# A change to a kernel

A Trainium2 kernel in Tile for eight cores. Each change is traced through the code before it is run; then its result is given, and at the end why.

## The inputs

From the reference program:

~~~python
D_MODEL = 2048
BATCH = 1
SEQ = 256
DEPTH = 1
GRID_W = 64
N_DIFF_HEADS = 8
DIFF_QK_DIM = 64
DIFF_V_DIM = 2 * DIFF_QK_DIM
DIFF_QK_COLS = N_DIFF_HEADS * 2 * DIFF_QK_DIM
DIFF_WIDTH = N_DIFF_HEADS * DIFF_V_DIM
Q_BLOCK = 128
N_NA_HEADS = 8
NA_HEAD_DIM = 128
NA_WIDTH = N_NA_HEADS * NA_HEAD_DIM
NA_KR_MAX = 8
NA_KC = 16
NA_SPAN = 2 * NA_KC
IN_COLS = 2 * DIFF_QK_COLS + DIFF_WIDTH + 3 * NA_WIDTH + 2 * D_MODEL
D_FF = 5632
CONV_W = 3
LN_EPS = 1e-5
RMS_EPS = 1e-5
DEEPNORM_ALPHA = (2.0 * DEPTH) ** 0.25
DEEPNORM_BETA = (8.0 * DEPTH) ** -0.25
kernel_name = "hybrid_diffattn_natten_convffn_deepnorm"
_drawn_inputs = setup_float32
def setup_float32(seed: int = 0) -> dict:
    key = jax.random.key(0)
    ks = jax.random.split(key, 21)
    f32 = jnp.float32
    n = lambda k, shape, s: jax.random.normal(k, shape, f32) * s
    L = DEPTH
    return {
        "x": jax.random.normal(ks[0], (BATCH, SEQ, D_MODEL), f32),
        "w_in": n(ks[1], (L, D_MODEL, IN_COLS), D_MODEL ** -0.5),
        "b_in": n(ks[2], (L, IN_COLS), 0.02),
        "lam_q1": n(ks[3], (L, DIFF_QK_DIM), 0.1),
        "lam_k1": n(ks[4], (L, DIFF_QK_DIM), 0.1),
        "lam_q2": n(ks[5], (L, DIFF_QK_DIM), 0.1),
        "lam_k2": n(ks[6], (L, DIFF_QK_DIM), 0.1),
        "subln_g": 1.0 + n(ks[7], (L, DIFF_V_DIM), 0.02),
        "rpb": n(ks[8], (L, N_NA_HEADS, 2 * NA_KR_MAX - 1, 2 * NA_KC - 1), 0.02),
        "w_branch_a": n(ks[9], (L, DIFF_WIDTH, D_MODEL), DIFF_WIDTH ** -0.5),
        "w_branch_b": n(ks[10], (L, NA_WIDTH, D_MODEL), NA_WIDTH ** -0.5),
        "w_out": n(ks[11], (L, D_MODEL, D_MODEL), DEEPNORM_BETA * D_MODEL ** -0.5),
        "ln1_g": 1.0 + n(ks[12], (L, D_MODEL), 0.02),
        "ln1_b": n(ks[13], (L, D_MODEL), 0.02),
        "w_up": n(ks[14], (L, D_MODEL, 2 * D_FF), D_MODEL ** -0.5),
        "conv_w": n(ks[15], (L, CONV_W, 2 * D_FF), CONV_W ** -0.5),
        "conv_b": n(ks[16], (L, 2 * D_FF), 0.02),
        "w_down": n(ks[17], (L, D_FF, D_MODEL), DEEPNORM_BETA * D_FF ** -0.5),
        "ln2_g": 1.0 + n(ks[18], (L, D_MODEL), 0.02),
        "ln2_b": n(ks[19], (L, D_MODEL), 0.02),
    }
def setup_float32(seed=0):
    import zlib
    import numpy as np
    out = dict(_drawn_inputs(seed))
    spreads = {}
    factors = {'lam_q1': 8.0,
     'lam_k1': 6.632,
     'lam_q2': 34.297,
     'lam_k2': 3.084,
     'subln_g': 8.0,
     'rpb': 64.0,
     'ln1_g': 2.77,
     'conv_b': 6.401,
     'ln2_g': 8.067,
     'ln2_b': 8.287,
     'ln1_b': 6.197}
    for name, (base, spread) in spreads.items():
        noise = np.random.default_rng([zlib.crc32(name.encode()), seed]).standard_normal(out[name].shape)
        drawn = base * np.exp(spread * noise) if base else spread * noise
        out[name] = __import__('jax').numpy.asarray(drawn.astype(out[name].dtype))
    for name, factor in factors.items():
        out[name] = (out[name] * factor).astype(out[name].dtype)
    return out
def setup_inputs():
    return {k: jnp.asarray(v).astype(jnp.bfloat16) for k, v in setup_float32(0).items()}
~~~

## The kernel

This version passes the check below.

~~~python
import contextlib
import math
import ml_dtypes
import numpy as np
import concourse.bass as bass
import concourse.tile as tile
from concourse import mybir
F32 = mybir.dt.float32
BF16 = mybir.dt.bfloat16
ACT = mybir.ActivationFunctionType
ALU = mybir.AluOpType
AX = mybir.AxisListType
ALL = ("core_a", "core_b", "hbm")
ALPHA = 2.0 ** 0.25
LAMBDA_INIT = 0.8 - 0.6 * math.exp(0.0)
EPS = 1e-5
SEGS = ((0, 128), (128, 128))
DEPTH = 3
ENGINES = {
    mybir.EngineType.PE,
    mybir.EngineType.DVE,
    mybir.EngineType.Activation,
    mybir.EngineType.Pool,
    mybir.EngineType.SP,
}
GROUPS = [list(range(8))]
def input_shard_spec():
    return {
        "ln1_g": (None, ALL),
        "ln1_b": (None, ALL),
        "w_branch_a": (None, None, ALL),
        "w_branch_b": (None, None, ALL),
        "w_out": (None, None, ALL),
        "w_down": (None, None, ALL),
        "ln2_g": (None, ALL),
        "ln2_b": (None, ALL),
    }
P_SLOPE, P_QSCALE, P_LAM, P_RMS, P_GAIN, P_GAIN1 = 0, 2, 4, 5, 6, 7
def _consts():
    p = np.arange(128)
    ident = np.eye(128)
    q = np.arange(256).reshape(2, 128)
    k = np.arange(256)
    alib = -np.abs(q[:, :, None] - k[None, None, :]).transpose(1, 0, 2).reshape(128, 512)
    c = p % 64
    kc = k % 64
    start = np.clip(c - 8, 0, 48)
    valid = (kc[None, :] >= start[:, None]) & (kc[None, :] < start[:, None] + 16)
    mask = np.where(valid, 0.0, -1e30)
    flip = np.zeros((128, 128))
    for rr in range(2):
        for j in range(64):
            flip[rr * 64 + j, rr * 64 + 63 - j] = 1.0
    tables = np.stack(
        [np.concatenate([alib, 0 * flip], axis=1), np.concatenate([mask, mask, flip], axis=1)]
    )
    par = np.zeros((8, 128, 8))
    for r in range(8):
        kind, i = r % 2, r // 2
        if kind == 0:
            par[r, :, P_SLOPE] = 2.0 ** -(2 * i + 1)
            par[r, :, P_SLOPE + 1] = 2.0 ** -(2 * i + 2)
            par[r, 0:64, P_QSCALE] = 0.125
            par[r, 64:128, P_QSCALE + 1] = 0.125
            par[r, :, P_LAM] = 1.0
            par[r, :, P_RMS] = -0.5
            par[r, :, P_GAIN] = 1.0 - LAMBDA_INIT
        else:
            par[r, :, P_SLOPE : P_SLOPE + 2] = 1.0
            par[r, :, P_QSCALE] = 128.0 ** -0.5
            par[r, :, P_GAIN1] = 1.0
    return ident, tables, par
def kernel(tc: tile.TileContext, ins: dict, outs: list) -> None:
    with tc.manual_schedule(engines=ENGINES):
        _kernel(tc, ins, outs)
def _kernel(tc, ins, outs):
    nc = tc.nc
    out = outs[0]
    PE, V, S, P = nc.tensor, nc.vector, nc.scalar, nc.gpsimd
    def flat(name, offset, ap):
        t = ins[name]
        base = t[tuple(slice(None) for _ in t.shape)]
        return bass.AP(base.tensor, base.offset + offset, ap)
    ident_np, tables_np, par_np = _consts()
    ident_d = nc.inline_tensor(ident_np.astype(ml_dtypes.bfloat16), name="c_ident")
    tables_d = nc.inline_tensor(tables_np.astype(ml_dtypes.bfloat16), name="c_tables")
    par_d = nc.inline_tensor(par_np.astype(np.float32), name="c_par")
    with (
        tc.sbuf_pool(name="sb", bufs=1) as sb,
        tc.psum_pool(name="pp", bufs=8) as pp,
    ):
        early_cm = tc.sbuf_pool(name="early", bufs=1)
        early = early_cm.__enter__()
        def ps(shape, dtype=F32):
            return pp.tile(shape, dtype, tag="ps", name="ps")
        def mm(o, w, r, start, stop):
            PE.matmul(o, w, r, start=start, stop=stop, skip_group_check=True)
        xT = sb.tile([128, 16, 256], BF16, name="xT")
        oh_all = [sb.tile([128, 8, 256], BF16, name=f"oh_all{h}") for h in range(2)]
        y_all = [sb.tile([128, 8, 2, 128], BF16, name=f"y_all{s}") for s in range(2)]
        u_all = sb.tile([128, 2, 8, 2, 129], BF16, name="u_all")
        st_all = sb.tile([8, 2, 2, 256], BF16, name="st_all")
        g_all = sb.tile([128, 5, 8, 256], BF16, name="g_all")
        gt_all = sb.tile([128, 4, 256], BF16, name="gt_all")
        s2_all = [sb.tile([128, 8, 6], F32, name=f"s2_all{s}") for s in range(2)]
        o_all = [sb.tile([128, 8, 256], BF16, name=f"o_all{s}") for s in range(2)]
        ident = sb.tile([128, 128], BF16, name="ident")
        wq = early.tile([128, 16, 256], BF16, name="wq")
        wk_ = early.tile([128, 16, 256], BF16, name="wk_")
        wv = early.tile([128, 16, 256], BF16, name="wv")
        wg = early.tile([128, 2, 16, 256], BF16, name="wg")
        cst = early.tile([128, 640], BF16, name="cst")
        stg = early.tile([8, 128], BF16, name="stg")
        sts = early.tile([5, 128], BF16, name="sts")
        stc = early.tile([128, 128], BF16, name="stc")
        vec = sb.tile([128, 8], F32, name="vec")
        lvec = sb.tile([128, 5], F32, name="lvec")
        cvec = sb.tile([128, 44], F32, name="cvec")
        wa = sb.tile([128, 8, 256], BF16, name="wa")
        wb = sb.tile([128, 8, 256], BF16, name="wb")
        wo = sb.tile([128, 16, 256], BF16, name="wo")
        wu = sb.tile([128, 16, 1472], BF16, name="wu")
        par = sb.tile([128, 8], F32, name="par")
        bv = early.tile([1, 256], BF16, name="bv")
        lamv = early.tile([128, 4, 64], BF16, name="lamv")
        rel = early.tile([128, 2, 2, 256], BF16, name="rel")
        g2 = sb.tile([128, 256], BF16, name="g2")
        b2 = sb.tile([128, 256], BF16, name="b2")
        def mat(name):
            return ins[name][0]
        queue = []
        def load(dst, src, depth=None, after=None):
            i = nc.sync.dma_start(out=dst, in_=src)
            waits = [] if after is None else [after]
            if depth is not None and len(queue) >= depth:
                waits.append(queue[-depth])
            for w in waits:
                tc.add_manual_dep(
                    i.ins, w.ins.name,
                    mybir.DependencyInfo(mybir.DependencyClass.Sync, mybir.DependencyReason.DATA),
                    reason="loads give way to exchanges",
                )
            queue.append(i)
        ones = sb.tile([128, 128], BF16, name="ones")
        onesm = sb.tile([8, 128], BF16, name="onesm")
        epst = sb.tile([128, 1], F32, name="epst")
        onet = sb.tile([128, 1], F32, name="onet")
        xot = sb.tile([128, 2, 256], BF16, name="xot")
        def body(cc, stack):
            sems = list(cc.sems)
            def bcast(dst, src, pat, **how):
                s = sems.pop(0)
                n = cc.remote_dma_broadcast_einops(dst, src, remote_sem=s, repeat=pat, **how)
                cc.wait_inc(s, n, acquire=[dst])
            xf = wg[:, 0].rearrange("p k c -> p (k c)").rearrange("p (t c) -> p t c", t=2)
            x2 = ins["x"][0].rearrange("(t p) c -> p t c", p=128)
            def load_x(c, eng):
                eng.dma_start(out=xf[:, :, c * 512 : (c + 1) * 512], in_=x2[:, :, c * 512 : (c + 1) * 512])
            load_x(0, S)
            S.dma_start(out=ident[:], in_=ident_d[:, :])
            load_x(1, S)
            pid = nc.partition_id()
            kind, pair = pid & 1, pid >> 1
            col0 = kind * 3072 + pair * 256
            S.preload_act_table_set("natural_log_exp_and_others")
            P.memset(stc[:], 0.0)
            V.memset(ones[:], 1.0)
            V.memset(xot[:], 0.0)
            V.memset(onesm[:], 1.0 / 2048.0)
            V.memset(epst[:], EPS)
            V.memset(onet[:], 1.0)
            bi = ins["b_in"]
            w2 = mat("w_in").rearrange("(k p) c -> p k c", p=128)
            def load_qkv(dst, g, ks, after=None):
                for k in ks:
                    load(dst[:, k : k + 4, :], w2[:, k : k + 4, bass.ds(col0 + g * 1024, 256)], after=after)
            def load_gate(g):
                for k in range(0, 16, 4):
                    load(wg[:, g, k : k + 4, :], w2[:, k : k + 4, bass.ds(pid * 256 + 6144 + 2048 * g, 256)])
            load_qkv(wq, 0, (0,))
            load_x(2, nc.sync)
            load_qkv(wq, 0, (4,))
            load_x(3, nc.sync)
            load_qkv(wq, 0, (8, 12))
            for g in range(2):
                P.dma_start(
                    out=stg[2 * g : 2 * g + 2, :],
                    in_=bi[0, bass.ds(col0 + g * 1024, 256)].rearrange("(m c) -> m c", c=128),
                )
            for g in range(2):
                P.dma_start(
                    out=stg[4 + 2 * g : 6 + 2 * g, :],
                    in_=bi[0, bass.ds(pid * 256 + 6144 + 2048 * g, 256)].rearrange("(m c) -> m c", c=128),
                )
            P.dma_start(out=par[:], in_=par_d[bass.ds(pid, 1), :, :].rearrange("o p f -> p (o f)"))
            warm = ps([128, 2, 256])
            for _ in range(6):
                mm(warm[:], ones[:], xot[:], True, True)
            def turn_x(c):
                for half in range(2):
                    px = ps([128, 2, 256], BF16)
                    k0 = 4 * c + 2 * half
                    for k in range(2):
                        for t in range(2):
                            PE.transpose(
                                px[:, k, t * 128 : (t + 1) * 128], xf[:, t, (k0 + k) * 128 : (k0 + k + 1) * 128], ident[:]
                            )
                    (V.tensor_copy, S.copy)[half](xT[:, k0 : k0 + 2, :], px[:])
            P.dma_start(out=sts[0:1, :], in_=ins["subln_g"][0:1, :])
            for j, n in enumerate(("ln1_g", "ln1_b")):
                P.dma_start(out=sts[1 + 2 * j : 3 + 2 * j, :], in_=ins[n][0, :].rearrange("(m c) -> m c", c=128))
            P.dma_start(out=bv[:], in_=bi[0:1, bass.ds(col0 + 2048, 256)])
            for i, n in enumerate(("lam_q1", "lam_k1", "lam_q2", "lam_k2")):
                P.dma_start(out=lamv[:, i, :], in_=flat(n, 0, [[0, 128], [1, 64]]))
            for t in range(4):
                src = ins["conv_w"][0, t, :] if t < 3 else ins["conv_b"][0, :]
                src = src.rearrange("(g c) -> g c", c=5632)
                for g in range(2):
                    P.dma_start(
                        out=stc[11 * t + 5 * g : 11 * t + 5 * g + 5, :],
                        in_=src[g, bass.ds(pid * 704, 640)].rearrange("(i c) -> i c", c=128),
                    )
                    P.dma_start(
                        out=stc[11 * t + 10 : 11 * t + 11, 64 * g : 64 * g + 64],
                        in_=src[g : g + 1, bass.ds(pid * 704 + 640, 64)],
                    )
            P.dma_start(out=g2[:], in_=flat("ln2_g", 0, [[0, 128], [1, 256]]))
            P.dma_start(out=b2[:], in_=flat("ln2_b", 0, [[0, 128], [1, 256]]))
            load_qkv(wk_, 1, range(0, 16, 4))
            load(cst[:], tables_d[bass.ds(kind, 1), :, :].rearrange("o p f -> p (o f)"))
            for h in range(2):
                for t in range(2):
                    for rr in range(2):
                        nc.sync.dma_start(
                            out=rel[rr * 64 : (rr + 1) * 64, h, t, :].rearrange("p (r c) -> p r c", r=4),
                            in_=flat(
                                "rpb", pair * 930 + (h * 465 + (7 - 2 * t - rr) * 31 - 48), [[1, 64], [31, 4], [1, 64]]
                            ),
                        )
                load_qkv(wv, 2, (0, 4) if h == 0 else (8, 12))
            def load_to(dst, n, ks, after=None):
                src = mat(n).rearrange("(k p) c -> p k c", p=128)
                for k in ks:
                    load(dst[:, k : k + 4], src[:, k : k + 4], DEPTH, after)
            wup = mat("w_up").rearrange("(k p) (g c) -> p k g c", p=128, c=5632)
            up_parts = {
                "g0": (0, 0, 256, 0, 4), "v0": (1, 0, 256, 768, 4),
                "g1": (0, 256, 448, 256, 2), "v1": (1, 256, 448, 1024, 2),
            }
            chunks = [(part, k) for part in up_parts for k in range(0, 16, up_parts[part][4])]
            def load_up(n, after, depth=DEPTH):
                for _ in range(min(n, len(chunks))):
                    part, k = chunks.pop(0)
                    g, c0, c1, d0, kk = up_parts[part]
                    load(
                        wu[:, k : k + kk, d0 : d0 + c1], wup[:, k : k + kk, g, bass.ds(pid * 704 + c0, c1)], depth, after
                    )
            tmp_cm = tc.sbuf_pool(name="tmp", bufs=1, reuse_waits="tile")
            tmp = tmp_cm.__enter__()
            def v1(r):
                return vec[:, r : r + 1]
            def qk_mm(pq, w, order):
                for k in order:
                    for h in range(2):
                        mm(pq[:, h, :], w[:, k, h * 128 : (h + 1) * 128], xT[:, k, :], k == 0 and h == 0, k == 15)
            pq = ps([128, 2, 256])
            turn_x(0)
            turn_x(1)
            for c in range(4):
                qk_mm(pq, wq, range(4 * c, 4 * c + 4))
                if c < 2:
                    turn_x(c + 2)
            load_gate(0)
            load_gate(1)
            nc.sync.dma_start(out=xot[:], in_=xT[:, bass.ds(pid * 2, 2), :])
            load_to(wa, "w_branch_a", (0, 4))
            load_to(wb, "w_branch_b", (0, 4))
            load_to(wo, "w_out", (0,))
            pk = [ps([128, 256]) for _ in range(2)]
            for k in range(16):
                mm(pk[0][:], wk_[:, k, 0:128], xT[:, k, :], k == 0, k == 15)
            pvec = ps([128, 8], BF16)
            PE.transpose(pvec[:], stg[:], ident[0:8, 0:8])
            V.tensor_copy(vec[:], pvec[:])
            qz = tmp.tile([128, 2, 2, 256], BF16, name="qz")
            bq1 = tmp.tile([128, 2], F32, name="bq1")
            V.tensor_scalar(bq1[:], vec[:, 0:2], par[:, P_QSCALE + 1 : P_QSCALE + 2], None, ALU.mult)
            for h in range(2):
                V.tensor_scalar(qz[:, h, 0, :], pq[:, h, :], v1(h), par[:, P_QSCALE : P_QSCALE + 1], ALU.add, ALU.mult)
            for h in range(2):
                S.activation(
                    qz[:, h, 1, :], pq[:, h, :], ACT.Identity, bias=bq1[:, h : h + 1],
                    scale=par[:, P_QSCALE + 1 : P_QSCALE + 2],
                )
            slid = tmp.tile([128, 2, 128], BF16, name="slid")
            for h in range(2):
                V.tensor_scalar(slid[:, h, :], ident[:], par[:, P_SLOPE + h : P_SLOPE + h + 1], None, ALU.mult)
            lprod = tmp.tile([128, 2, 64], F32, name="lprod")
            V.tensor_tensor(lprod[:], lamv[:, 0::2, :], lamv[:, 1::2, :], ALU.mult)
            ldot = tmp.tile([128, 2], F32, name="ldot")
            V.tensor_reduce(ldot[:], lprod[:], AX.X, ALU.add)
            lexp = tmp.tile([128, 2], F32, name="lexp")
            S.activation(lexp[:], ldot[:], ACT.Exp)
            nlam = tmp.tile([128, 1], F32, name="nlam")
            V.tensor_scalar(nlam[:], lexp[:, 1:2], lexp[:, 0:1], -LAMBDA_INIT, ALU.subtract, ALU.add)
            V.tensor_tensor(nlam[:], nlam[:], par[:, P_LAM : P_LAM + 1], ALU.mult)
            for k in range(16):
                mm(pk[1][:], wk_[:, k, 128:256], xT[:, k, :], k == 0, k == 15)
            kk_ = [tmp.tile([128, 256], BF16, name=f"kk{h}") for h in range(2)]
            S.activation(kk_[0][:], pk[0][:], ACT.Identity, bias=v1(2))
            V.tensor_scalar(kk_[1][:], pk[1][:], v1(3), None, ALU.add)
            am = [tmp.tile([128, 2, 256], BF16, name=f"am{h}") for h in range(2)]
            held = []
            def normalise(h, t, sm, pe):
                rc = tmp.tile([128, 2], F32, name="rc", bufs=2)
                V.reciprocal(rc[:], sm[:])
                V.tensor_scalar(pe[:, 1, :], pe[:, 1, :], rc[:, 1:2], nlam[:], ALU.mult, ALU.mult)
                V.scalar_tensor_tensor(am[h][:, t, :], pe[:, 0, :], rc[:, 0:1], pe[:, 1, :], ALU.mult, ALU.add)
            for h in range(2):
                for t in range(2):
                    sc = ps([128, 2, 256])
                    mm(
                        sc[:], slid[:, h, :],
                        cst[:, t * 256 : (t + 1) * 256].unsqueeze(1).broadcast_to((128, 2, 256)), True, False,
                    )
                    mm(sc[:, 0, :], cst[:, 512:640], rel[:, h, t, :], False, False)
                    for j in range(2):
                        mm(sc[:, j, :], qz[:, h, j, t * 128 : (t + 1) * 128], kk_[h][:], False, True)
                    nm = tmp.tile([128, 2], F32, name="nm", bufs=4)
                    V.tensor_reduce(nm[:], sc[:], AX.X, ALU.max, negate=True)
                    sm = tmp.tile([128, 2], F32, name="sm", bufs=4)
                    pe = tmp.tile([128, 2, 256], F32, tag="pe", name="pe", bufs=4)
                    for j in range(2):
                        S.activation(
                            pe[:, j, :], sc[:, j, :], ACT.Exp, bias=nm[:, j : j + 1], accum_out=sm[:, j : j + 1]
                        )
                    held.append((h, t, sm, pe))
            for args in held:
                normalise(*args)
            vt = [tmp.tile([128, 256], BF16, name=f"vt{t}") for t in range(2)]
            pv = {}
            def value_mm(t, k0, k1):
                if k0 == 0:
                    pv[t] = ps([128, 256])
                for k in range(k0, k1):
                    mm(pv[t][:], xT[:, k, t * 128 : (t + 1) * 128], wv[:, k, :], k == 0, False)
                if k1 == 16:
                    mm(pv[t][:], ones[0:1, :], bv[:], False, True)
                    S.copy(vt[t][:], pv[t][:])
            value_mm(0, 0, 16)
            value_mm(1, 0, 4)
            pg = {}
            sig = [sb.tile([128, 4, 128], F32, name=f"sig{s}") for s in range(2)]
            def gate_mm(g, s, k0, k1):
                if k0 == 0:
                    pg[g, s] = ps([128, 2, 128])
                for k in range(k0, k1):
                    for m in range(2):
                        mm(
                            pg[g, s][:, m, :], wg[:, g, k, m * 128 : (m + 1) * 128],
                            xT[:, k, s * 128 : (s + 1) * 128], k == 0 and m == 0, k == 15,
                        )
            def sigmoid(g, s):
                zt = tmp.tile([128, 2, 128], F32, name="zt", bufs=2)
                for m in range(2):
                    V.tensor_scalar(zt[:, m, :], pg[g, s][:, m, :], v1(4 + 2 * g + m), -80.0, ALU.add, ALU.max)
                d = sig[s][:, 2 * g : 2 * g + 2, :]
                S.activation(d, zt[:], ACT.Exp, scale=-1.0)
                S.activation(d, d, ACT.Ln, bias=onet[:])
                S.activation(d, d, ACT.Exp, scale=-1.0)
            po = [None, None]
            osq = tmp.tile([128, 2, 256], BF16, name="osq")
            orl = tmp.tile([128, 2, 256], F32, name="orl")
            oh = sb.tile([128, 2, 256], BF16, name="oh")
            def turn(h):
                pt = ps([128, 2, 256], BF16)
                for kt in range(2):
                    for t in range(2):
                        PE.transpose(
                            pt[:, kt, t * 128 : (t + 1) * 128], am[h][:, t, kt * 128 : (kt + 1) * 128], ident[:]
                        )
                aT = tmp.tile([128, 2, 256], BF16, name=f"aT{h}")
                V.tensor_copy(aT[:], pt[:])
                return aT
            def weigh(h, aT):
                po[h] = ps([128, 256])
                for kt in range(2):
                    mm(po[h][:], vt[kt][:, h * 128 : (h + 1) * 128], aT[:, kt, :], kt == 0, kt == 1)
                S.activation(osq[:, h, :], po[h][:], ACT.Square)
            def rms_mm(h):
                mm(pss[:, h, :], ones[:], osq[:, h, :], True, True)
            def rms():
                S.activation(orl[:], pss[:], ACT.Ln, bias=epst[:], scale=1.0 / 128.0)
                S.activation(orl[:], orl[:], ACT.Exp, scale=par[:, P_RMS : P_RMS + 1])
                for h in range(2):
                    i = V.scalar_tensor_tensor(oh[:, h, :], po[h][:], sgl[:], orl[:, h, :], ALU.mult, ALU.mult)
                    bcast(oh_all[h][:], oh[:, h, :], "R p f -> S p R f")
                return i
            aT0 = turn(0)
            value_mm(1, 4, 16)
            aT1 = turn(1)
            weigh(0, aT0)
            gate_mm(0, 0, 0, 2)
            weigh(1, aT1)
            pl = ps([128, 5], BF16)
            PE.transpose(pl[:], sts[:], ident[0:5, 0:5])
            V.tensor_copy(lvec[:], pl[:])
            sgl = sb.tile([128, 1], F32, name="sgl")
            V.tensor_scalar(sgl[:], lvec[:, 0:1], par[:, P_GAIN : P_GAIN + 1], par[:, P_GAIN1 : P_GAIN1 + 1], ALU.mult, ALU.add)
            pss = ps([128, 2, 256])
            rms_mm(0)
            gate_mm(0, 0, 2, 6)
            rms_mm(1)
            mark = rms()
            load_to(wo, "w_out", (4, 8, 12), mark)
            load_up(3, mark, 4)
            gate_mm(0, 0, 6, 16)
            gate_mm(1, 0, 0, 16)
            sigmoid(0, 0)
            gate_mm(0, 1, 0, 16)
            sigmoid(1, 0)
            sigmoid(0, 1)
            gate_mm(1, 1, 0, 4)
            pxm = ps([128, 256])
            for k in range(2):
                mm(pxm[:], ones[:], xT[:, k, :], k == 0, k == 1)
            xa = sb.tile([128, 2, 256], F32, name="xa")
            pab = [ps([128, 2, 2, 128]) for _ in range(2)]
            def branch_mm(s, h):
                for m in range(2):
                    for j in range(2):
                        w = (wa, wb)[j]
                        for i in range(4):
                            mm(
                                pab[s][:, m, j, :], w[:, 2 * i + h, m * 128 : (m + 1) * 128],
                                oh_all[h][:, 2 * i + j, s * 128 : (s + 1) * 128],
                                (h, j, m, i) == (0, 0, 0, 0), h == 1 and i == 3,
                            )
            def branch_out(s):
                ysend = sb.tile([128, 2, 128], BF16, name=f"ysend{s}")
                yt = tmp.tile([128, 2, 2, 128], F32, tag="pe", name="yt", bufs=4)
                sg = sig[s][:].rearrange("p (j m) f -> p m j f", m=2)
                for m in range(2):
                    V.tensor_tensor(yt[:, m], pab[s][:, m], sg[:, m], ALU.mult)
                    i = V.tensor_tensor(ysend[:, m], yt[:, m, 0], yt[:, m, 1], ALU.add)
                bcast(y_all[s][:], ysend[:], "R p m f -> S p R m f")
                return i
            branch_mm(0, 0)
            branch_mm(0, 1)
            load_up(2, branch_out(0), 4)
            gate_mm(1, 1, 4, 16)
            sigmoid(1, 1)
            branch_mm(1, 0)
            branch_mm(1, 1)
            load_up(1, branch_out(1))
            for m in range(2):
                V.scalar_tensor_tensor(xa[:, m, :], pxm[:], -1.0 / 256.0, xot[:, m, :], ALU.mult, ALU.add)
            pcv = ps([128, 128], BF16)
            PE.transpose(pcv[:], stc[:], ident[:])
            V.tensor_copy(cvec[:], pcv[:, 0:44])
            tmp_cm.__exit__(None, None, None)
            early_cm.__exit__(None, None, None)
            late = stack.enter_context(tc.sbuf_pool(name="late", bufs=1, reuse_waits="tile"))
            wk = stack.enter_context(tc.sbuf_pool(name="wk", bufs=2, reuse_waits="tile"))
            wd = late.tile([128, 8, 5, 256], BF16, name="wd")
            wdt = late.tile([128, 4, 256], BF16, name="wdt")
            u = late.tile([128, 2, 256], F32, name="u")
            stsend = sb.tile([1, 2, 2, 256], BF16, name="stsend")
            uqs = []
            for s, (t0, n) in enumerate(SEGS):
                usend = late.tile([128, 2, 129], BF16, name=f"usend{s}")
                uq = late.tile([128, 2, 2, n], BF16, name=f"uq{s}")
                V.tensor_copy(usend[:, :, 128:129], lvec[:, 1 + 2 * s : 3 + 2 * s].unsqueeze(2))
                ph = ps([128, 2, 128])
                for m in range(2):
                    for k in range(16):
                        mm(ph[:, m, :], wo[:, k, m * 128 : (m + 1) * 128], y_all[s][:, k // 2, k % 2, :], k == 0, k == 15)
                us = u[:, :, t0 : t0 + n]
                V.scalar_tensor_tensor(us, xa[:, :, t0 : t0 + n], ALPHA, ph[:], ALU.mult, ALU.add)
                V.tensor_scalar(usend[:, 0, 0:n], u[:, 0, t0 : t0 + n], lvec[:, 1:2], None, ALU.mult)
                mark = S.activation(usend[:, 1, 0:n], u[:, 1, t0 : t0 + n], ACT.Copy, scale=lvec[:, 2:3])
                bcast(u_all[:, s], usend[:], "R p m f -> S p R m f")
                if s == 0:
                    load_up(2, mark, 4)
                V.tensor_copy(uq[:, 0], us)
                S.activation(uq[:, 1], us, ACT.Square)
                uqs.append(uq)
            def stats(s):
                pst = ps([1, 2, 128])
                for m in range(2):
                    mm(pst[:], ones[:, 0:1], uqs[s][:, :, m, :], m == 0, m == 1)
                sl = slice(s * 128, s * 128 + 128)
                V.tensor_copy(stsend[:, 0, :, sl], pst[:])
                return V.tensor_tensor(stsend[:, 1, :, sl], pst[:], stsend[:, 0, :, sl], ALU.subtract)
            stats(0)
            def load_down():
                for i in (0, 1, 5, 2, 3, 4):
                    if i == 5:
                        for q in range(4):
                            load(
                                wdt[:, q, :],
                                flat("w_down", (640 + 16 * q) * 256, [[704 * 256, 8], [256, 16], [1, 256]]), 6,
                            )
                        continue
                    for r in (0, 4):
                        load(
                            wd[:, r : r + 4, i, :],
                            flat("w_down", (r * 704 + i * 128) * 256, [[256, 128], [704 * 256, 4], [1, 256]]), 6,
                        )
            def up_mm(pu, m, s):
                for k in range(16):
                    c = 640 if m == 10 else m * 128 if m < 5 else 128 + m * 128
                    w = wu[:, k, c : c + 128]
                    rhs = u_all[:, :, k // 2, k % 2, :] if s is None else u_all[:, s, k // 2, k % 2, :]
                    o = pu[:] if s is None else pu[:, s, :]
                    mm(o, w, rhs, k == 0, k == 15)
            order = [0, 1, 5, 6, 2, 3, 7, 8, 10, 4, 9]
            NF = 3
            pus = [ps([128, 2, 129]) for _ in range(NF)]
            for i in range(NF):
                up_mm(pus[i], order[i], 0)
                if i == 0:
                    mark = stats(1)
                    load_up(99, mark, 5)
                    load_down()
                    bcast(st_all[:], stsend[:], "R p e j f -> S (R p) e j f")
            up_mm(pus[0], order[0], 1)
            pmv = ps([128, 2, 256])
            for e in range(2):
                mm(pmv[:], onesm[:], st_all[:, e], e == 0, e == 1)
            nmean = late.tile([128, 256], F32, name="nmean")
            V.tensor_scalar(nmean[:], pmv[:, 0, :], -1.0, None, ALU.mult)
            msq = late.tile([128, 256], F32, name="msq")
            S.activation(msq[:], pmv[:, 0, :], ACT.Square)
            rstd = late.tile([128, 256], F32, name="rstd")
            V.tensor_tensor(rstd[:], pmv[:, 1, :], msq[:], ALU.subtract)
            S.activation(rstd[:], rstd[:], ACT.Ln, bias=epst[:])
            S.activation(rstd[:], rstd[:], ACT.Exp, scale=-0.5)
            ag = late.tile([128, 4], F32, name="ag")
            P.tensor_scalar(ag[:], lvec[:, 1:5], ALPHA, None, ALU.mult)
            cs = late.tile([128, 11], F32, name="cs")
            P.tensor_tensor(cs[:], cvec[:, 0:11], cvec[:, 11:22], ALU.add)
            P.tensor_tensor(cs[:], cs[:], cvec[:, 22:33], ALU.add)
            r2 = rstd[:].rearrange("p (s t) -> p s t", s=2)
            nm2 = nmean[:].rearrange("p (s t) -> p s t", s=2)
            glu, todo = {}, []
            g2n = late.tile([128, 256], BF16, name="g2n")
            P.tensor_scalar(g2n[:], g2[:], -1.0, None, ALU.mult)
            x1t = late.tile([128, 2, 256], F32, name="x1t")
            x1a = late.tile([128, 2, 256], BF16, name="x1a")
            def folded(m, pu):
                c12 = wk.tile([128, 2], F32, name="c12", bufs=3)
                S.copy(c12[:], pu[:, :, 128])
                cbx = wk.tile([128, 1], F32, name="cbx", bufs=3)
                S.activation(
                    cbx[:], c12[:, 1:2], ACT.Identity, bias=cvec[:, 33 + m : 34 + m], scale=cs[:, m : m + 1]
                )
                hb = wk.tile([128, 258], F32, name="hb", bufs=3)
                S.mul(hb[:, 0:258:257], c12[:, 1:2].broadcast_to((128, 2)), -1.0)
                return m, pu, c12, cbx, hb
            def shifted(m, pu, c12, cbx, hb):
                hin = hb[:, 1:257]
                V.scalar_tensor_tensor(
                    hin.rearrange("p (s t) -> p s t", s=2), nm2, c12[:, 0:1], pu[:, :, 0:128], ALU.mult, ALU.add
                )
                (V if m == order[-1] else P).tensor_tensor(hin, hin, rstd[:], ALU.mult)
                cx = wk.tile([128, 256], F32, name="cx")
                S.activation(cx[:], hin, ACT.Identity, bias=cbx[:], scale=cvec[:, 11 + m : 12 + m])
                return m, hb, cx
            def gated(m, hb, cx):
                V.scalar_tensor_tensor(cx[:], hb[:, 0:256], cvec[:, m : m + 1], cx[:], ALU.mult, ALU.add)
                cv = wk.tile([128, 256], BF16, name="cv")
                V.scalar_tensor_tensor(cv[:], hb[:, 2:258], cvec[:, 22 + m : 23 + m], cx[:], ALU.mult, ALU.add)
                if m == 10:
                    gl = wk.tile([64, 256], BF16, name="glt", bufs=1)
                    S.activation(gl[:], cv[0:64, :], ACT.Gelu)
                    vv = wk.tile([64, 256], BF16, name="vvt", bufs=1)
                    V.tensor_copy(vv[:], cv[64:128, :])
                    def tail():
                        gts = late.tile([64, 256], BF16, name="gts")
                        V.tensor_tensor(gts[:], gl[:], vv[:], ALU.mult)
                        bcast(gt_all[:], gts[:], "R (q a) f -> S (R a) q f", sizes={"a": 16})
                    todo.append(tail)
                elif m < 5:
                    gl = wk.tile([128, 256], BF16, name="gl", bufs=4)
                    S.activation(gl[:], cv[:], ACT.Gelu)
                    glu[m] = gl
                else:
                    i = m - 5
                    gs = late.tile([128, 256], BF16, name=f"gs{i}")
                    V.tensor_tensor(gs[:], glu[i][:], cv[:], ALU.mult)
                    bcast(g_all[:, i], gs[:], "R p f -> S p R f")
            def step(idx, m):
                if idx < NF:
                    pu = pus[idx]
                    if idx > 0:
                        up_mm(pu, m, 1)
                else:
                    pu = ps([128, 2, 129])
                    up_mm(pu, m, None)
                return folded(m, pu)
            NT = len(order)
            fold, held = step(0, order[0]), None
            S.preload_act_table(ACT.Gelu)
            for idx in range(NT):
                cur = fold
                if idx + 1 < NT:
                    fold = step(idx + 1, order[idx + 1])
                nxt = shifted(*cur)
                while todo:
                    todo.pop(0)()
                if held is not None:
                    gated(*held)
                held = nxt
                if idx in (5, 6):
                    for k in range(8 * idx - 40, 8 * idx - 32, 4):
                        P.tensor_copy(wu[:, k : k + 4, 704:768], wu[:, k : k + 4, 1408:1472])
                if idx in (1, 2, 3, 4):
                    m = (idx - 1) // 2
                    if idx % 2:
                        P.tensor_tensor(x1t[:, m, :], u[:, m, :], nmean[:], ALU.add)
                    else:
                        P.tensor_tensor(x1t[:, m, :], x1t[:, m, :], rstd[:], ALU.mult)
            gated(*held)
            for m in range(2):
                S.activation(
                    x1a[:, m, :], x1t[:, m, :], ACT.Identity, bias=ag[:, 2 + m : 3 + m], scale=ag[:, m : m + 1]
                )
            S.preload_act_table_set("natural_log_exp_and_others")
            pd = [ps([128, 256]) for _ in range(2)]
            def down_mm(s, i):
                t0 = s * 128
                if i == 5:
                    for q in range(4):
                        mm(pd[s][:], gt_all[:, q, t0 : t0 + 128], wdt[:, q, :], False, False)
                else:
                    for r in range(8):
                        mm(pd[s][:], g_all[:, i, r, t0 : t0 + 128], wd[:, r, i, :], i == 0 and r == 0, i == 4 and r == 7)
            def plain(s):
                for m in range(2):
                    mm(pd[s][:, m * 128 : (m + 1) * 128], x1a[:, m, s * 128 : (s + 1) * 128], ident[:], False, False)
            for i in (0, 1, 2, 3, 5):
                down_mm(0, i)
            for i in (0, 1):
                down_mm(1, i)
            plain(0)
            down_mm(0, 4)
            for i in (2, 3, 5):
                down_mm(1, i)
            plain(1)
            down_mm(1, 4)
            def spread(s):
                s2 = late.tile([128, 6], F32, name=f"s2send{s}")
                V.bn_stats(s2[:], pd[s][:])
                bcast(s2_all[s][:], s2[:], "R p f -> S p R f")
                gpt = late.tile([128, 256], F32, name=f"gpt{s}")
                V.tensor_tensor(gpt[:], pd[s][:], g2[:], ALU.mult)
                return gpt
            def finish(s, gpt):
                mv = sb.tile([128, 2], F32, name=f"mv{s}")
                V.bn_aggr(mv[:], s2_all[s][:])
                V.scalar_tensor_tensor(gpt[:], g2n[:], mv[:, 0:1], gpt[:], ALU.mult, ALU.add)
                rs = sb.tile([128, 1], F32, name=f"rs2{s}")
                S.activation(rs[:], mv[:, 1:2], ACT.Ln, bias=epst[:])
                S.activation(rs[:], rs[:], ACT.Exp, scale=-0.5)
                osend = late.tile([128, 256], BF16, name=f"osend{s}")
                V.scalar_tensor_tensor(osend[:], gpt[:], rs[:], b2[:], ALU.mult, ALU.add)
                return osend
            def store(s, p0, p1):
                nc.sync.dma_start(
                    out=out[0, s * 128 + p0 : s * 128 + p1, :], in_=o_all[s][p0:p1].rearrange("p r f -> p (r f)")
                )
            o0 = finish(0, spread(0))
            bcast(o_all[0][0:64], o0[0:64], "R p f -> S p R f")
            p1 = spread(1)
            bcast(o_all[0][64:128], o0[64:128], "R p f -> S p R f")
            for p0 in (0, 64):
                store(0, p0, p0 + 64)
            o1 = finish(1, p1)
            for p0 in (0, 64):
                bcast(o_all[1][p0 : p0 + 64], o1[p0 : p0 + 64], "R p f -> S p R f")
            for p0 in (0, 64):
                store(1, p0, p0 + 64)
        shared = [*oh_all, *y_all, u_all, st_all, g_all, gt_all, *s2_all, *o_all]
        with (
            tc.collective(replica_groups=GROUPS, shared_outs=[t[:] for t in shared], sems=22) as cc,
            contextlib.ExitStack() as stack,
        ):
            body(cc, stack)
~~~

## The check

Each version is built for the chip and then run in the instruction-level simulator with its race detector on. The run must end, and the outputs must be finite and agree with the reference within bounds. A version can fail by a data race, a semaphore race, a deadlock, NaN or inf, wrong values, a read of memory that it has not written, or a refusal by the build. The simulator fills memory that was never written with NaN and refuses most reads of bytes that still belong to an earlier tile. Tile gives a tile its slot at its first write; tiles of one tag take their slots in the order in which the code first writes them, while other ready work may be reordered; a deadlock over slots is found when the kernel is built.

## Change 1, to the kernel above

~~~diff
--- before.py
+++ after.py
@@ -177,22 +177,17 @@
             def load_gate(g):
                 for k in range(0, 16, 4):
                     load(wg[:, g, k : k + 4, :], w2[:, k : k + 4, bass.ds(pid * 256 + 6144 + 2048 * g, 256)])
+            for r0, c0, step in ((0, col0, 1024), (4, pid * 256 + 6144, 2048)):
+                S.dma_start(
+                    out=stg[r0 : r0 + 4, :].rearrange("(g m) c -> g m c", m=2),
+                    in_=flat("b_in", c0, [[step, 2], [128, 2], [1, 128]]),
+                )
+            S.dma_start(out=par[:], in_=par_d[bass.ds(pid, 1), :, :].rearrange("o p f -> p (o f)"))
             load_qkv(wq, 0, (0,))
             load_x(2, nc.sync)
             load_qkv(wq, 0, (4,))
             load_x(3, nc.sync)
             load_qkv(wq, 0, (8, 12))
-            for g in range(2):
-                P.dma_start(
-                    out=stg[2 * g : 2 * g + 2, :],
-                    in_=bi[0, bass.ds(col0 + g * 1024, 256)].rearrange("(m c) -> m c", c=128),
-                )
-            for g in range(2):
-                P.dma_start(
-                    out=stg[4 + 2 * g : 6 + 2 * g, :],
-                    in_=bi[0, bass.ds(pid * 256 + 6144 + 2048 * g, 256)].rearrange("(m c) -> m c", c=128),
-                )
-            P.dma_start(out=par[:], in_=par_d[bass.ds(pid, 1), :, :].rearrange("o p f -> p (o f)"))
             warm = ps([128, 2, 256])
             for _ in range(6):
                 mm(warm[:], ones[:], xot[:], True, True)
@@ -276,9 +271,6 @@
             load_to(wa, "w_branch_a", (0, 4))
             load_to(wb, "w_branch_b", (0, 4))
             load_to(wo, "w_out", (0,))
-            pk = [ps([128, 256]) for _ in range(2)]
-            for k in range(16):
-                mm(pk[0][:], wk_[:, k, 0:128], xT[:, k, :], k == 0, k == 15)
             pvec = ps([128, 8], BF16)
             PE.transpose(pvec[:], stg[:], ident[0:8, 0:8])
             V.tensor_copy(vec[:], pvec[:])
@@ -295,15 +287,9 @@
             slid = tmp.tile([128, 2, 128], BF16, name="slid")
             for h in range(2):
                 V.tensor_scalar(slid[:, h, :], ident[:], par[:, P_SLOPE + h : P_SLOPE + h + 1], None, ALU.mult)
-            lprod = tmp.tile([128, 2, 64], F32, name="lprod")
-            V.tensor_tensor(lprod[:], lamv[:, 0::2, :], lamv[:, 1::2, :], ALU.mult)
-            ldot = tmp.tile([128, 2], F32, name="ldot")
-            V.tensor_reduce(ldot[:], lprod[:], AX.X, ALU.add)
-            lexp = tmp.tile([128, 2], F32, name="lexp")
-            S.activation(lexp[:], ldot[:], ACT.Exp)
-            nlam = tmp.tile([128, 1], F32, name="nlam")
-            V.tensor_scalar(nlam[:], lexp[:, 1:2], lexp[:, 0:1], -LAMBDA_INIT, ALU.subtract, ALU.add)
-            V.tensor_tensor(nlam[:], nlam[:], par[:, P_LAM : P_LAM + 1], ALU.mult)
+            pk = [ps([128, 256]) for _ in range(2)]
+            for k in range(16):
+                mm(pk[0][:], wk_[:, k, 0:128], xT[:, k, :], k == 0, k == 15)
             for k in range(16):
                 mm(pk[1][:], wk_[:, k, 128:256], xT[:, k, :], k == 0, k == 15)
             kk_ = [tmp.tile([128, 256], BF16, name=f"kk{h}") for h in range(2)]
@@ -335,6 +321,16 @@
                             pe[:, j, :], sc[:, j, :], ACT.Exp, bias=nm[:, j : j + 1], accum_out=sm[:, j : j + 1]
                         )
                     held.append((h, t, sm, pe))
+                if h == 0:
+                    lprod = tmp.tile([128, 2, 64], F32, name="lprod")
+                    V.tensor_tensor(lprod[:], lamv[:, 0::2, :], lamv[:, 1::2, :], ALU.mult)
+                    ldot = tmp.tile([128, 2], F32, name="ldot")
+                    V.tensor_reduce(ldot[:], lprod[:], AX.X, ALU.add)
+                    lexp = tmp.tile([128, 2], F32, name="lexp")
+                    S.activation(lexp[:], ldot[:], ACT.Exp)
+                    nlam = tmp.tile([128, 1], F32, name="nlam")
+                    V.tensor_scalar(nlam[:], lexp[:, 1:2], lexp[:, 0:1], -LAMBDA_INIT, ALU.subtract, ALU.add)
+                    V.tensor_tensor(nlam[:], nlam[:], par[:, P_LAM : P_LAM + 1], ALU.mult)
             for args in held:
                 normalise(*args)
             vt = [tmp.tile([128, 256], BF16, name=f"vt{t}") for t in range(2)]
@@ -447,12 +443,12 @@
                 return i
             branch_mm(0, 0)
             branch_mm(0, 1)
-            load_up(2, branch_out(0), 4)
+            load_up(3, branch_out(0), 4)
             gate_mm(1, 1, 4, 16)
             sigmoid(1, 1)
             branch_mm(1, 0)
             branch_mm(1, 1)
-            load_up(1, branch_out(1))
+            mark = branch_out(1)
             for m in range(2):
                 V.scalar_tensor_tensor(xa[:, m, :], pxm[:], -1.0 / 256.0, xot[:, m, :], ALU.mult, ALU.add)
             pcv = ps([128, 128], BF16)
@@ -480,8 +476,7 @@
                 V.tensor_scalar(usend[:, 0, 0:n], u[:, 0, t0 : t0 + n], lvec[:, 1:2], None, ALU.mult)
                 mark = S.activation(usend[:, 1, 0:n], u[:, 1, t0 : t0 + n], ACT.Copy, scale=lvec[:, 2:3])
                 bcast(u_all[:, s], usend[:], "R p m f -> S p R m f")
-                if s == 0:
-                    load_up(2, mark, 4)
+                load_up(2 - s, mark, 4)
                 V.tensor_copy(uq[:, 0], us)
                 S.activation(uq[:, 1], us, ACT.Square)
                 uqs.append(uq)
@@ -499,13 +494,13 @@
                         for q in range(4):
                             load(
                                 wdt[:, q, :],
-                                flat("w_down", (640 + 16 * q) * 256, [[704 * 256, 8], [256, 16], [1, 256]]), 6,
+                                flat("w_down", (640 + 16 * q) * 256, [[704 * 256, 8], [256, 16], [1, 256]]), DEPTH,
                             )
                         continue
                     for r in (0, 4):
                         load(
                             wd[:, r : r + 4, i, :],
-                            flat("w_down", (r * 704 + i * 128) * 256, [[256, 128], [704 * 256, 4], [1, 256]]), 6,
+                            flat("w_down", (r * 704 + i * 128) * 256, [[256, 128], [704 * 256, 4], [1, 256]]), DEPTH,
                         )
             def up_mm(pu, m, s):
                 for k in range(16):
@@ -514,7 +509,7 @@
                     rhs = u_all[:, :, k // 2, k % 2, :] if s is None else u_all[:, s, k // 2, k % 2, :]
                     o = pu[:] if s is None else pu[:, s, :]
                     mm(o, w, rhs, k == 0, k == 15)
-            order = [0, 1, 5, 6, 2, 3, 7, 8, 10, 4, 9]
+            order = [0, 1, 5, 6, 2, 3, 7, 8, 4, 10, 9]
             NF = 3
             pus = [ps([128, 2, 129]) for _ in range(NF)]
             for i in range(NF):
@@ -639,16 +634,14 @@
             def plain(s):
                 for m in range(2):
                     mm(pd[s][:, m * 128 : (m + 1) * 128], x1a[:, m, s * 128 : (s + 1) * 128], ident[:], False, False)
-            for i in (0, 1, 2, 3, 5):
-                down_mm(0, i)
-            for i in (0, 1):
-                down_mm(1, i)
-            plain(0)
-            down_mm(0, 4)
-            for i in (2, 3, 5):
-                down_mm(1, i)
-            plain(1)
-            down_mm(1, 4)
+            for s in range(2):
+                for i in (0, 1):
+                    down_mm(s, i)
+            for s in range(2):
+                for i in (2, 3, 5):
+                    down_mm(s, i)
+                plain(s)
+                down_mm(s, 4)
             def spread(s):
                 s2 = late.tile([128, 6], F32, name=f"s2send{s}")
                 V.bn_stats(s2[:], pd[s][:])
@@ -671,9 +664,9 @@
                     out=out[0, s * 128 + p0 : s * 128 + p1, :], in_=o_all[s][p0:p1].rearrange("p r f -> p (r f)")
                 )
             o0 = finish(0, spread(0))
-            bcast(o_all[0][0:64], o0[0:64], "R p f -> S p R f")
+            for p0 in (0, 64):
+                bcast(o_all[0][p0 : p0 + 64], o0[p0 : p0 + 64], "R p f -> S p R f")
             p1 = spread(1)
-            bcast(o_all[0][64:128], o0[64:128], "R p f -> S p R f")
             for p0 in (0, 64):
                 store(0, p0, p0 + 64)
             o1 = finish(1, p1)
~~~

### Trace

1. Hunks in order.
 - `stg` gets two DMAs on `S` in place of four on `P`, with `rearrange("(g m) c -> g m c", m=2)`. `par` also moves from `P` to `S`.
 - `pk` allocation and the `pk[0]` matmuls move after `pvec`, `qz` and `slid` (tag `ps`).
 - The `lprod`/`ldot`/`lexp`/`nlam` block moves into the score loop under `if h == 0:`.
 - `load_up` counts become 3, none (`mark = branch_out(1)`), and `load_up(2 - s, mark, 4)`. They touch `wu` and `queue`.
 - `load_down` uses depth `DEPTH` (3) instead of 6. It touches `wd` and `wdt`.
 - `order` swaps 10 and 4 near its end.
 - The `down_mm` order changes, in the banks of `pd[0]` and `pd[1]`.
 - The second half of the `o_all[0]` broadcast is issued before `spread(1)`.

2. `stg` source. For (r0, c0, step) = (0, col0, 1024), element (g, m, c) is `b_in[col0 + 1024g + 128m + c]`. The removed loop put the same value in row 2g + m. For (4, pid*256+6144, 2048) the rows are 4 to 7, and the values match again. The sources agree in content.

3. `stg` destination. Is the three-level view legal in SBUF? Its levels are [2 rows, 2], [1 row, 2], [1, 128], so level 1 steps a whole partition. The Trainium skill, in its DMA engine page, warns that a non-leading SBUF dim stepping whole partitions is mis-addressed, because the partition comes from dim 0 only. Taken literally, rows 1, 3, 5 and 7 would stay unwritten and `PE.transpose(pvec[:], stg[:], ...)` would read them. However, the two outer levels are row-major contiguous and collapse to [1 row, 4], which is legal. Whether the builder collapses them is not in the printed lines. The suspicion stays open, with a possible read of unwritten rows.

4. `par` on `S`. Its first reader is `V.tensor_scalar(bq1[:], ..., par[:, P_QSCALE + 1 : ...])`, much later, and Tile derives that dependency from the tile. `pid`, `kind` and `pair` are defined before these lines. The move is sound.

5. `pk` and slots. In first-write order the `ps` tiles are: warm 1, four `px` 2-5, `pq` 6, four `px` 7-10, `pvec` 11, `pk[0]` 12, `pk[1]` 13. By the time a ninth tile is needed, warm has no reader left and each `px` has only its copy to `xT`. `pvec` is released by `V.tensor_copy(vec[:], pvec[:])`, and `pq` by the `qz` ops. None of these waits on `pk`, so no cycle forms. The first `pk` reader, `S.activation(kk_[0][:], pk[0][:], ...)`, still follows both matmul runs.

6. `nlam`. The block is traced once, at h = 0, after two entries of `held`. `normalise` runs only in `for args in held:` after both h trips, so the name and bytes exist by then. `lamv` and `par` are loaded well before. The `Exp` there reads `ldot`, written just above. Nothing fails here.

7. `load_up` counts. `chunks` holds 4 + 4 + 8 + 8 = 24 entries. The new calls take 3, 3, 2 and 1, so 9 go before `load_up(99, mark, 5)`, which takes the other 15. The old calls took 3, 2, 1 and 2, which is 8. Coverage of `wu` is complete either way. In `load`, `queue[-depth]` always names an older load, and `after` names an already traced instruction, so waits point backward. Depth 3 in `load_down` also points backward. No deadlock appears.

8. `order = [0, 1, 5, 6, 2, 3, 7, 8, 4, 10, 9]`, by index: 0:0, 1:1, 2:5, 3:6, 4:2, 5:3, 6:7, 7:8, 8:4, 9:10, 10:9. Does m = 10 still find its folded columns? The copies to `wu[:, k : k + 4, 704:768]` run at idx 5 (k = 0, 4) and idx 6 (k = 8, 12). `step(9, 10)` is called at idx 8, after both. Yes.

9. `glu` slots. `gl` has 4 slots, written for m = 0, 1, 2, 3, 4. The fifth reuses that of m = 0, whose reader is `gated(5)` at idx 3. m = 4 is gated at idx 9, long after. `gated(9)` reads `glu[4]`, written by then. No cycle.

10. The deferred `tail`. `todo.append(tail)` happens inside `gated(10)`, and `while todo: todo.pop(0)()` stands inside the loop, before `gated(*held)`. By hand for the last trips with NT = 11:
 - idx 8: cur is m = 4. `todo` is empty; `gated(8)` runs; held becomes m = 4.
 - idx 9: cur is m = 10. `todo` is empty; `gated(4)` runs; held becomes m = 10.
 - idx 10: cur is m = 9. `shifted(9)` runs; `todo` is still empty at the while; `gated(10)` runs and appends `tail`; held becomes m = 9.
 - The loop ends. `gated(*held)` after it handles m = 9 and contains no drain.
 
 With the old order m = 10 was idx 8, `gated(10)` ran at idx 9, and the while at idx 10 called `tail`. Now nobody calls it.

11. Consequence. `tail` holds the only write of `gts` and the only `bcast(gt_all[:], gts[:], ...)`. Does any other line write `gt_all`? A search finds its allocation, the `shared` list and the read in `down_mm`: `mm(pd[s][:], gt_all[:, q, t0 : t0 + 128], wdt[:, q, :], False, False)`. The list entry supplies an address, not data. `down_mm(0, 5)` and `down_mm(1, 5)` still run, on every core, since the program is the same on all. They read 4 × 256 columns that nothing wrote, and no peer sends them.

12. Semaphores for the missing exchange. `bcast` pops a semaphore only when called. Calls now number 2 + 2 + 2 + 1 + 5 + 0 + 2 + 4 = 18 of 22, in the same order on all cores. With no `wait_inc` for `gt_all`, nothing hangs there; the matmul goes ahead.

13. `down_mm` order. `pd[0]` starts with `i == 0 and r == 0` in `down_mm(0, 0)`, and `pd[1]` in `down_mm(1, 0)`. They are separate tiles, each padded to a bank, so neither start clears the other's bits. The stop comes at i = 4, r = 7, last for each s. Accumulation is intact apart from i = 5.

14. `o_all[0]` broadcasts. Both halves read `o0`, finished before them, and the stores follow both. The semaphore allocation order shifts, equally on every core. Sound.

15. Weighing. Step 10 is certain on every schedule: the tail of the gated product is never computed or exchanged, and PE reads a `gt_all` that was never written. The read itself comes before any NaN in an output, so an unwritten read is the first named fault, with NaN the other face of it. The `stg` view of step 3, if it bites, is also a read of unwritten rows. The forecast is a failure by reading memory never written.

Verdict before the run: it reads memory that it has not written, or goes out of bounds (chance of passing: 3 in 100).

### Result

The version read memory that it had not written, or went out of bounds.

~~~text
concourse.bass_interp.WorkerFailure: Worker process crashed during simulation: 1 (exit code 1), 2 (exit code 1), 3 (exit code 1), 4 (exit code 1), 5 (exit code 1), 6 (exit code 1), 7 (exit code 1), 8 (exit code 1)
Worker 1 raised ValueError: stg_124: access pattern [[256, 2], [1, 256]] at element offset 0, with 2-byte elements, spans bytes [0, 512) of each partition, counted from the tensor's first byte there, but the tensor's bytes there are [0, 256). On trn2 a run past the end does not wrap into the next partition: it lands on whatever is allocated after the tensor in the same one. Keep the access inside the tensor, or allocate one tensor that covers the whole range
(The other workers' errors are in this exception's `raised`, and on stderr.)
~~~

## Trying a fix

Step 3 suspected this: `stg_124` at offset 0 is the r0 = 0 view, folded to [[256, 2], [1, 256]], 512 bytes against 256-byte rows. The repair needs rows in dim 0 alone: `stg[r0 : r0 + 4, :]`. Step 10's undrained `tail`, hidden behind it, needs a drain after the loop.

~~~diff
--- before.py
+++ after.py
@@ -180,5 +180,5 @@
             for r0, c0, step in ((0, col0, 1024), (4, pid * 256 + 6144, 2048)):
                 S.dma_start(
-                    out=stg[r0 : r0 + 4, :].rearrange("(g m) c -> g m c", m=2),
+                    out=stg[r0 : r0 + 4, :],
                     in_=flat("b_in", c0, [[step, 2], [128, 2], [1, 128]]),
                 )
@@ -617,4 +617,6 @@
                     else:
                         P.tensor_tensor(x1t[:, m, :], x1t[:, m, :], rstd[:], ALU.mult)
+            while todo:
+                todo.pop(0)()
             gated(*held)
             for m in range(2):
~~~

The destination is now four rows of 256 bytes, and its 512 elements meet the source in the same order; the `wdt` loads already pair a flat tile with a three-level source. The drain runs `tail` once, before `gated(9)`, on every core, so `gt_all` is filled and 19 of 22 semaphores are used. The remaining risks are the unequal shapes with a register offset and a fault in the moved loads or slots that the crash hid. Chance of passing: 88 in 100.

The patched version passed the check.

The run confirms the two hunks together: the refusal of `stg` is gone and the outputs agree in the simulator; the patched version was not run on a chip. The first hunk cures the refused access and keeps both folded DMAs on `S`. The second gives `gt_all` its writer and keeps the new `order`, but no run tested it alone or showed its absence failing. The patch gives up no part of the change, and the code shows no other place to mend.

## Why change 1 failed

Rows of `stg` hold 128 elements, so in the view by `(g m)` the level of m continues straight into the level of c, and the two join into one run of two rows' length. Only the level of g was left to step partitions.

The Trainium skill's DMA engine page gives the rule that the partition comes from dim 0 only, and that a run past the end stays in the same partition. The m = 1 half would therefore land on whatever follows `stg`, and would not reach row 2g + 1. In the passing kernel each of the four `P.dma_start` calls into `stg` wrote a plain two-row slice.

On a chip, by that page, such a DMA builds and runs and puts bias data in unrelated SBUF bytes: harm, not run.

The trace in hindsight. The outcome was reached by a wrong first cause. Step 15 ranked step 10's undrained `tail` first; the run stopped at `stg`. Step 3 raised the right place and cited the right rule, then weakened it. False there, as a reading of the view that is built: "the two outer levels are row-major contiguous and collapse to [1 row, 4], which is legal"; the two inner levels were merged and refused. Step 15 is false in "an unwritten read is the first named fault": the first named fault was the DMA's own access to `stg`, refused for running past the tensor's bytes. The read of unwritten rows that steps 3 and 15 attach to the `stg` view could only come after that access.

The `gt_all` fault of steps 10 and 11 holds in the code but was not reached; the patched version drains `todo` before the last `gated(*held)`. Recounts agree: 24 chunks, 9 then 15, and 18 broadcasts in the failing version, 19 once `tail` is called.

To carry over. For any DMA with an SBUF side, such as one folded from several, check that the SBUF side steps partitions in dim 0 alone (a destination walked through a DGE shape register is exempt from this) and stays within the tensor's bytes in each partition; where the SBUF side of a plain DMA copy would otherwise step whole partitions in a later dim, do that regrouping on the DRAM side or with separate DMAs.
